# A change to a kernel

A Trainium2 kernel in Tile. Each change is traced through the code before it is run; then its result is given, and at the end why.

## The inputs

From the reference program:

~~~python
D_MODEL = 1024
BATCH = 1
SEQ = 1024
DEPTH = 1
DEC_BATCH = 8
DEC_SEQ = 8
PAST_LEN = 256
PAGE_SIZE = 128
RET_HEADS = 4
RET_DK = 128
RET_DV = 256
RET_QK = RET_HEADS * RET_DK
RET_V = RET_HEADS * RET_DV
RET_CHUNK = 128
ROPE_BASE = 10000.0
POOL_WINDOWS = (2, 4, 8, 16)
POOL_GROUPS = 4
POOL_GDIM = 128
POOL_WIDTH = POOL_GROUPS * POOL_GDIM
POOL_BUF = 15
NSA_HEADS = 8
NSA_KV_HEADS = 2
NSA_GROUP = NSA_HEADS // NSA_KV_HEADS
NSA_DH = 64
NSA_WIDTH = NSA_HEADS * NSA_DH
NSA_KV = NSA_KV_HEADS * NSA_DH
L_CMP = 32
L_SEL = 64
N_SEL = 16
WINDOW = 512
Q_BLOCK = 128
FORCE_SCORE = 1e4
N_BUCKETS = 32
MAX_DIST = 128
EPS = 1e-6
IN_SIZES = (RET_QK, RET_QK, RET_V, RET_V,
            POOL_WIDTH, POOL_WIDTH,
            NSA_WIDTH, NSA_KV, NSA_KV, NSA_KV, NSA_KV, NSA_KV, NSA_KV, 3 * NSA_HEADS, NSA_WIDTH,
            3 * D_MODEL)
D_IN = sum(IN_SIZES)
kernel_name = "hybrid_retention_pool_nsa_decoder_step"
~~~

The reference program's inputs, by name, type and shape:

~~~text
x_prompt: float32 [1, 1024, 1024]
x_sample: float32 [8, 8, 1024]
state_ret: float32 [1, 8, 4, 128, 256]
state_pool: float32 [1, 8, 15, 512]
cache_win: float32 [1, 8, 256, 2, 2, 64]
cache_cmp: float32 [1, 20, 128, 2, 2, 64]
cache_sel: float32 [1, 20, 128, 2, 2, 64]
page_table: int32 [8, 2]
norm_gain: float32 [1, 1024]
w_in: float32 [1, 1024, 8984]
w_pool: float32 [1, 4, 128, 128]
pool_scale: float32 [1, 512]
pe_cmp: float32 [1, 32, 2, 2, 64]
w_ck: float32 [1, 64, 64]
w_cv: float32 [1, 64, 64]
w_br_a: float32 [1, 1024, 1024]
w_br_b: float32 [1, 512, 1024]
w_br_c: float32 [1, 512, 1024]
w_out: float32 [1, 1024, 1024]
rel_bias: float32 [32, 8]
final_gain: float32 [1024]
~~~

## The kernel

This version passes the check below. Parts that the changes do not touch are left out, as marked.

~~~python
import math
from collections import deque
from itertools import chain, islice
from contextlib import ExitStack, contextmanager, nullcontext
import numpy as np
import concourse.bass as bass
import concourse.tile as tile
from concourse import mybir
F32 = mybir.dt.float32
F16 = mybir.dt.float16
BF16 = mybir.dt.bfloat16
I32 = mybir.dt.int32
AF = mybir.ActivationFunctionType
ALU = mybir.AluOpType
PSUM = bass.MemoryType.PSUM
DRAM = bass.MemoryType.DRAM
P = 128
# ... lines 18 to 31 left out
R_PJ, R_SA, R_SB = 3, 3, 2
# ... lines 33 to 59 left out
def shape_constants():
# ... lines 61 to 101 left out
    for g, w in enumerate((2, 4, 8, 16)):
# ... lines 103 to 105 left out
class Kern:
    def __init__(self, ctx, tc, d, stage=99):
        self.tc = tc
        self.nc = tc.nc
        self.d = d
        self.ctx = ctx
        self.stage = stage
        self.n = 0
        self.wq = tc.nc.sync
        self.wn, self.wp3 = {}, None
        self.post = None
        self.marks = {}
    def nm(self, s):
        self.n += 1
        return f"{s}_{self.n}"
    @contextmanager
    def behind(self):
        with ExitStack() as es:
            for x in list(self.marks.values()):
                es.enter_context(self.tc.issue_after(x.ins))
            yield
    def pool(self, es, name, bufs=1, space=None, side=None):
        kw = {"reuse_waits": "tile"}
        if space is not None:
            kw["space"] = space
        if side is not None:
            kw["side"] = side
        return es.enter_context(self.tc.tile_pool(name=name, bufs=bufs, **kw))
    def run(self):
        ctx = self.ctx
        right = ExitStack()
        self.setup(ctx)
        with ExitStack() as es:
            self.kvstore(es)
            with ExitStack() as e1:
                self.phase_kv(e1)
            rp = self.pool(right, "gate", side="right")
            self.ga = rp.tile([P, 8, NG, 2, 32], F16, tag="ga", name="ga", bufs=1)
            self.rp = rp
            self.gc = rp.tile([P, 4, NG, 2, 32], F16, tag="gc", name="gc", bufs=1)
            with ExitStack() as e1:
                sp = self.pool(e1, "attw", bufs=2)
                ps = self.pool(e1, "aps", bufs=1, space=PSUM)
                self.pjb = A_PJ
                self.wq = self.nc.scalar
# ... lines 151 to 158 stand in the diff
                    deque(fill, 0)
                self.eq = self.nc.sync
        with ExitStack() as eo:
            self.smc = self.pool(eo, "smc")
            self.pjb = R_PJ
            with ExitStack() as es:
                self.psb, ppj, psa = [self.pool(es, x, bufs=1, space=PSUM) for x in ("rpsb", "rppj", "rpsa")]
                self.retention(es, ppj, psa, right)
            self.gbp = self.pool(right, "gbp", side="right")
            self.gb = self.gbp.tile([P, 4, NG, 2, 32], F16, tag="gb", name="gb", bufs=1)
            with ExitStack() as es:
                psb, ps, pst = [self.pool(es, x, bufs=1, space=PSUM) for x in ("spsb", "sppj", "spst")]
                sp = self.pool(es, "smp", bufs=1)
                pool = self.pooling(es, ps, pst)
                next(pool)
                with self.behind():
                    self.sample_attention(sp, psb, pst)
                next(pool, None)
                self.out_weights(self.pool(es, "wout"))
        with ExitStack() as es:
            self.output(es)
        right.close()
        if self.post:
            self.post(self)
    def wtile(self, shape, dtype, tag):
        n = self.wn[tag] = self.wn.get(tag, -1) + 1
        if self.wp3 and n % 3 == 2:
            return self.wp3.tile(shape, dtype, tag=tag, name=self.nm(tag), bufs=1)
        return self.wp.tile(shape, dtype, tag=tag, name=self.nm(tag), bufs=2)
    def wsplit(self, hi, lo, raw):
        nc = self.nc
        a = nc.scalar.activation(hi, raw, AF.Copy, scale=WS)
        b = nc.vector.scalar_tensor_tensor(lo, raw, WS, hi, op0=ALU.mult, op1=ALU.subtract)
        return {"ACT": a, "DVE": b}
    def load_c(self, *srcs, out=None):
        nc = self.nc
        raw = self.wtile([P, 1024], F32, "raw")
        o = 0
        for src in srcs:
            n = src.shape[0]
            self.loaded = self.wq.dma_start(raw[:, o:o + n].rearrange("p (k c) -> p k c", c=P),
                                            src.rearrange("(k p) c -> p k c", p=P))
            o += n
# ... lines 202 to 204 left out
    def load_t(self, pool, cols, tag, bufs, out=None, spare=(), between=None):
        nc = self.nc
        n = sum(x[1] for x in cols)
# ... lines 208 to 227 left out
    def load_r(self, pool, h):
        hi, lo = [pool.tile([P, 8, 512], F16, tag="rw" + x, name=self.nm("rw" + x), bufs=2) for x in "hl"]
        w = self.d["w_in"][0]
        for k in range(8):
            raw = self.wtile([P, 1024], F32, "raw")
            r = slice(k * P, k * P + P)
# ... lines 234 to 248 left out
            self.marks["PE"] = nc.tensor.matmul(out, xl, hi[:, k, c0:c0 + n], start=False, stop=(k == 7))
    def cols2(self, out, xh, xl, hi, lo, c0, n):
        nc = self.nc
        n2 = n // 2
        for k in range(8):
            for a, b, c in ((xh, hi, 0), (xh, lo, 1), (xl, hi, 2)):
                for s in range(2):
                    cs = slice(c0 + s * n2, c0 + s * n2 + n2)
# ... lines 257 to 278 left out
        nc, d = self.nc, self.d
        self.cp = self.pool(es, "const")
        self.pp = self.pool(es, "persist")
        self.wp = self.pool(es, "wpipe")
        self.dr = self.pool(es, "scratch", space=DRAM)
        cp = self.cp
        self.ident = cp.tile([P, P], F32, name="ident")
        self.id16 = cp.tile([P, P], F16, name="id16")
        self.a4 = cp.tile([P, 4], F32, name="a4")
        self.half = cp.tile([P, 1], F32, name="half")
        nc.vector.memset(self.half, -0.5)
        self.xh = self.pp.tile([P, 8, NTOK], F16, tag="xh", name="xh", bufs=1)
        self.xl = self.pp.tile([P, 8, NTOK], F16, tag="xl", name="xl", bufs=1)
    def load_x(self, xp, t):
        nc, d = self.nc, self.d
        x = xp.tile([P, 1024], F32, tag="x", name=self.nm("x"), bufs=2)
        src = d["x_sample"].rearrange("b t c -> (b t) c") if t == 8 else d["x_prompt"][0, t * P:(t + 1) * P, :]
        if t == 0:
            nc.sync.dma_start(x[:, :512], src[:, :512])
            nc.sync.dma_start(x[:, 512:], src[:, 512:])
        else:
            nc.sync.dma_start(x[:self.tm(t)], src)
        return x
    def norm_first(self, xp, ps):
        nc, d = self.nc, self.d
        x = self.load_x(xp, 0)
        nc.sync.dma_start(self.ident, d["c_ident"])
        gcol = xp.tile([P, 8], F32, name="gcol", bufs=1)
        nc.sync.dma_start(gcol, d["gain_cols"])
        xs = xp.tile([P, 1024], F32, tag="xs", name=self.nm("xs"), bufs=2)
        ss = xp.tile([P, 2], F32, tag="ss", name=self.nm("ss"), bufs=2)
        nc.scalar.activation(xs[:, :512], x[:, :512], AF.Square, accum_out=ss[:, 0:1])
        nc.vector.tensor_tensor_reduce(out=xs[:, 512:], in0=x[:, 512:], in1=x[:, 512:], scale=1.0, scalar=0.0,
                                       op0=ALU.mult, op1=ALU.add, accum_out=ss[:, 1:2])
        nc.vector.tensor_tensor(ss[:, 0:1], ss[:, 0:1], ss[:, 1:2], op=ALU.add)
        self.rsqrt(ss[:, 1:2], ss[:, 0:1], 1.0 / 1024)
        dg = xp.tile([P, P], F32, name="dg", bufs=1)
        nc.vector.tensor_scalar(dg, self.ident, ss[:, 1:2], None, op0=ALU.mult)
        self.first = []
        for q in range(2):
            tp = ps.tile([P, 4, P], F32, tag="tk", name=self.nm("tp"), bufs=2)
            for k in range(4):
                kk = q * 4 + k
                nc.tensor.matmul(tp[:, k, :], x[:, kk * P:(kk + 1) * P], dg, start=True, stop=True)
# ... lines 323 to 328 stand in the diff
            self.first.append(dict(self.marks))
    def norm_tile(self, xp, ps, gain, t, x=None):
        nc, d = self.nc, self.d
        m = self.tm(t)
        if x is None:
            x = self.load_x(xp, t)
        xs = xp.tile([P, 1024], F32, tag="xs", name=self.nm("xs"), bufs=2)
        ss = xp.tile([P, 2], F32, tag="ss", name=self.nm("ss"), bufs=2)
        nc.scalar.activation(xs[:m], x[:m], AF.Square, accum_out=ss[:m, 0:1])
        self.rsqrt(ss[:m, 1:2], ss[:m, 0:1], 1.0 / 1024)
        nc.vector.scalar_tensor_tensor(xs[:m], x[:m], ss[:m, 1:2], gain[:m], op0=ALU.mult, op1=ALU.mult)
        if t >= N_DMA:
            xd = xp.tile([P, 2, 1024], F16, tag="xd", name=self.nm("xd"), bufs=1)
            nc.scalar.copy(xd[:m, 0], xs[:m])
            nc.vector.tensor_tensor(xd[:m, 1], xs[:m], xd[:m, 0], op=ALU.subtract)
            for a, dst in enumerate((self.xh, self.xl)):
                nc.sync.dma_start_transpose(dst[:, :, t * P:t * P + m], xd[:m, a])
            return
        for q in range(2):
            tp = ps.tile([P, 4, P], F32, tag="tk", name=self.nm("tp"), bufs=2)
            for k in range(4):
                kk = q * 4 + k
                nc.tensor.transpose(tp[:, k, :m], xs[:m, kk * P:(kk + 1) * P], self.ident[:m, :m])
            hi = self.xh[:, q * 4:q * 4 + 4, t * P:t * P + m]
            lo = self.xl[:, q * 4:q * 4 + 4, t * P:t * P + m]
            nc.scalar.copy(hi, tp[:, :, :m])
            nc.vector.tensor_tensor(lo, tp[:, :, :m], hi, op=ALU.subtract)
    def rsqrt(self, out, ss, scale):
        nc = self.nc
        m = out.shape[0]
        nc.vector.tensor_scalar(out, ss, scale, 1e-6, op0=ALU.mult, op1=ALU.add)
        nc.gpsimd.tensor_tensor(out, out, self.half[:m], op=ALU.pow)
    def kvstore(self, es):
        self.ac = self.pool(es, "attc")
        ac = self.ac
        self.vst = ac.tile([P, 8, 2, 2, 2, 64], F16, name="vst")
        self.kcst = ac.tile([P, 2, 2, 32], F16, name="kcst")
        self.vbd = ac.tile([P, 2, 2, 4, 64], F16, name="vbd")
        self.lnb = ac.tile([P, 1], F32, name="lnb")
        self.cfar = ac.tile([P, 8], F32, name="cfar")
        self.gate = ac.tile([P, 8, 24], F32, name="gate")
        self.wmask = ac.tile([P, P], BF16, name="wmask")
        self.idb = ac.tile([P, P], BF16, name="idb")
        ak = self.pool(es, "attk")
        self.kst = ak.tile([P, 8, 1024], F16, name="kst")
        self.qst = ak.tile([P, 8, 1024], F16, name="qst")
        ab = self.pool(es, "attb")
        self.tnear = ab.tile([P, 8, 256], F32, name="tnear")
        self.tcmp = ab.tile([P, 8, 60], F32, name="tcmp")
        pp = self.pp
        self.kns = pp.tile([P, 4, 64], F16, name="kns")
        self.vns = pp.tile([P, 2, 2, 64], F16, name="vns")
        self.qsd = self.dr.tile([P, 2, 8, 64], F16, name="qsd")
        self.gates = pp.tile([P, 4, 3], F32, name="gates")
        self.pm = pp.tile([P, 2], F32, name="pm")
# ... lines 384 to 396 stand in the diff
            nc.sync.dma_start(oh[s], d["c_onehot"][:, s * 512:s * 512 + 512])
        for s in range(4):
            nc.tensor.matmul(pt[32 * s:32 * s + 32], rb, oh[s], start=True, stop=True, tile_position=(0, 32 * s))
        bt = bp.tile([P, 512], F32, name="bt", bufs=1)
        nc.vector.tensor_copy(bt, pt)
        for s in range(4):
            nc.sync.dma_start(self.btab[:, s * 512:s * 512 + 512], bt[32 * s:32 * s + 8])
        wm = bp.tile([P, P], F32, name="wm", bufs=1)
        nc.sync.dma_start(wm, d["c_wmask"])
        nc.vector.tensor_copy(self.wmask, wm)
        with self.behind():
            nc.vector.tensor_copy(self.idb, self.ident)
        nc.vector.memset(self.lnb, LN_PS)
        cf = bp.tile([P, 8], F32, name="cf", bufs=1)
        nc.sync.dma_start(cf, d["rel_bias"][31:32, :].broadcast_to([P, 8]))
        nc.vector.tensor_scalar(self.cfar, cf, 8.0, None, op0=ALU.mult)
        nc.vector.tensor_copy(self.tcmp[:, :, 0:22], self.cfar[:, :, None].to_broadcast([P, 8, 22]))
        nc.vector.memset(self.tcmp[:, :, 32:60], NEG)
        for c in range(4):
            tr = bp.tile([P, 2, 289], F32, tag="tr", name=self.nm("tr"), bufs=1)
            nc.sync.dma_start(tr, self.bt_ap(Y0 - 127 + 2 * c * NY, [[1, P], [NY, 2], [1, 289]]))
            nc.gpsimd.tensor_copy(self.tnear[:, 2 * c:2 * c + 2], tr[:, :, 255::-1])
            nc.gpsimd.tensor_copy(self.tcmp[:, 2 * c:2 * c + 2, 22:32], tr[:, :, 288::-32])
    def cmp_weights(self, bp, ps):
        nc, d = self.nc, self.d
        pe = bp.tile([32, 256], F32, name="pe", bufs=1)
        nc.sync.dma_start(pe, d["pe_cmp"][0].rearrange("l a g d -> l (a g d)"))
        pt = ps.tile([P, 2], F32, tag="cm", name="pmps")
        for a in range(2):
            nc.tensor.matmul(pt[:, a:a + 1], pe[:, a * P:(a + 1) * P], self.a4[:32, 0:1], start=True, stop=True)
        nc.vector.tensor_copy(self.pm, pt)
        for g in range(2):
            for r in range(2):
                nc.sync.dma_start(self.wckd[g * 64:(g + 1) * 64, r, :], d["w_ck"][0])
            nc.sync.dma_start(self.wcvd[g * 64:(g + 1) * 64, :], d["w_cv"][0])
    def bt_ap(self, off, ap):
        b = self.btab[:, :]
        return bass.AP(tensor=b.tensor, offset=b.offset + off, ap=ap)
    def phase_kv(self, es):
        nc, d = self.nc, self.d
        wk = self.pool(es, "kvw")
        kp = self.pool(es, "kvp", bufs=2)
# ... lines 439 to 444 stand in the diff
                x = self.load_x(kp, 1)
                nc.sync.dma_start(gain, d["gain_rows"])
                with self.behind():
                    self.norm_tile(kp, ps, gain, 1, x)
        nq = [wk.tile([P, 8, 512], F16, name="nq" + x) for x in "hl"]
        spare = [x.rearrange("p k c -> p (k c)").bitcast(F32)[:, o:o + 1024] for x in nq for o in (0, 1024)]
        kh, kl = self.load_t(wk, [(C_KV, 792)], "kv", 1, spare=spare, between=between)
        cmt = kp.tile([P, 2, 32], F32, name="cmt", bufs=1)
        nc.sync.dma_start(self.a4, d["c_a4"])
        with self.behind():
            nc.vector.tensor_copy(self.id16, self.ident)
        for n in range(NT + 1):
            if n == 0:
                qh, ql = self.load_t(wk, [(C_NQ, 512)], "nq", 1, out=nq)
            if n + 2 < NT:
                self.norm_tile(kp, ps, gain, TILES[n + 2])
            if n == 0:
                self.cmp_weights(bp, ps)
            if n < NT:
                kvz = self.kv_tile(kp, bp, ps, kh, kl, TILES[n])
            if n:
                self.q_tile(kp, ps, qh, ql, TILES[n - 1])
            if n == NT:
                self.cmp_prompt(kp, ps, cmt)
            if n < NT and TILES[n] < 8:
# ... lines 470 to 480 stand in the diff
                    self.wng = self.load_c(d["w_in"][0][:, C_NG:C_NG + P])
    def cmp_prompt(self, kp, ps, cmt):
        nc = self.nc
# ... lines 484 to 501 stand in the diff
        kvz = kp.tile([P, 792], F32, tag="kvz", name=self.nm("kvz"), bufs=2)
        pa = ps.tile([P, 512], F32, tag="pj", name=self.nm("pj"), bufs=3)
        self.proj_t(pa, kh, kl, t, 0, 512)
        self.evac(kvz, 0, pa, 512, m)
        pb = ps.tile([P, 512], F32, tag="pj", name=self.nm("pj"), bufs=3)
        self.proj_t(pb[:, :280], kh, kl, t, 512, 280)
        self.evac(kvz, 512, pb, 280, m)
        rows = slice(t * P, (t + 1) * P)
        if t < 8:
            dst = lambda n, r: od[n][0, 0, r].rearrange("s a g c -> s (a g c)")
            nc.gpsimd.dma_start(dst("o_cmp_p", rows), kvz[:, 0:256])
            nc.gpsimd.dma_start(dst("o_sel_p", rows), kvz[:, 256:512])
            if t >= 4:
                nc.gpsimd.dma_start(dst("o_win_p", slice(t * P - 512, t * P - 384)), kvz[:, 512:768])
        else:
            dst = lambda n: od[n][0].rearrange("b s a g c -> (b s) (a g c)")
            nc.gpsimd.dma_start(dst("o_cmp_s"), kvz[:64, 0:256])
            nc.gpsimd.dma_start(dst("o_sel_s"), kvz[:64, 256:512])
            for b in range(8):
                nc.gpsimd.dma_start(od["o_win_s"][0, b, 256:264].rearrange("s a g c -> s (a g c)"),
                                  kvz[b * 8:b * 8 + 8, 512:768])
        kd = kp.tile([P, 2, 2, 2, 2, 64], F16, tag="kd", name=self.nm("kd"))
        for br in range(2):
            kin = kvz[:m, 256 + 256 * br:384 + 256 * br].rearrange("p (g c) -> p g c", c=64)
            if t < 8:
                kin = kin[:, :, None, :].to_broadcast([m, 2, 2, 64])
                khi, klo = kd[:m, br, :, 0], kd[:m, br, :, 1]
            else:
                khi, klo = kd[:m, br, :, 0, 0], kd[:m, br, :, 0, 1]
            nc.scalar.copy(khi, kin)
            nc.vector.tensor_tensor(klo, kin, khi, op=ALU.subtract)
        tk = None if K_DMA <= t < 8 else ps.tile([P, 8, P], F16, tag="tk", name=self.nm("tk"), bufs=2)
        if tk is None:
            self.marks["SP"] = nc.sync.dma_start_transpose(self.kst[:, :, rows], kd.rearrange("p r g b a c -> p (r g b a c)"))
        elif t < 8:
            for c in range(8):
                nc.tensor.transpose(tk[:, c], kd[:, c // 4, (c // 2) % 2, c % 2].rearrange("p a c -> p (a c)"),
                                    self.id16)
            nc.vector.tensor_copy(self.kst[:, :, rows], tk)
        else:
            for c in range(4):
                nc.tensor.transpose(tk[:, c, :64], kd[:64, c // 2, c % 2, 0].rearrange("p a c -> p (a c)"),
                                    self.id16[:64, :64])
            nc.vector.tensor_copy(self.kns, tk[:, :4, :64])
        if t < 8:
            for br in range(2):
                vin = kvz[:, 384 + 256 * br:512 + 256 * br].rearrange("p (g c) -> p g c", c=64)
                nc.scalar.copy(self.vst[:, t, br, :, 0], vin)
                nc.vector.tensor_tensor(self.vst[:, t, br, :, 1], vin, self.vst[:, t, br, :, 0], op=ALU.subtract)
        else:
            for br in range(2):
                vin = kvz[:64, 384 + 256 * br:512 + 256 * br].rearrange("p (g c) -> p g c", c=64)
                vo = self.vns[br * 64:br * 64 + 64]
                vt = kp.tile([64, 2, 2, 64], F16, tag="vt", name=self.nm("vt"))
                nc.scalar.copy(vt[:, :, 0], vin)
                nc.vector.tensor_tensor(vt[:, :, 1], vin, vt[:, :, 0], op=ALU.subtract)
                nc.vector.tensor_copy(vo, vt)
        ge = kp.tile([P, 24], F32, tag="ge", name=self.nm("ge"))
# ... lines 560 to 563 left out
        else:
            gs = kp.tile([64, 24], F32, name="gs", bufs=1)
# ... lines 566 to 569 left out
            with nc.allow_non_contiguous_dma(reason="gates by (head, token) rows"):
# ... lines 571 to 578 left out
    def cmp_means(self, ps, kvz, cmt, t):
        nc = self.nc
        cmps = ps.tile([P, 2, 4], F32, tag="cm", name=self.nm("cm"))
        for a in range(2):
            nc.tensor.matmul(cmps[:, a, :], kvz[:, a * P:(a + 1) * P], self.a4, start=True, stop=True)
        for a in range(2):
            nc.vector.tensor_scalar(cmt[:, a, 4 * t:4 * t + 4], cmps[:, a, :], self.pm[:, a:a + 1], None, op0=ALU.add)
    def q_tile(self, kp, ps, qh, ql, t):
        nc = self.nc
        m = self.tm(t)
        rows = slice(t * P, (t + 1) * P)
        pq = ps.tile([P, 512], F32, tag="pj", name=self.nm("pj"), bufs=3)
        self.proj_t(pq, qh, ql, t, 0, 512)
        qs = kp.tile([P, 8, 2, 64], F16, tag="qs", name=self.nm("qs"))
# ... lines 593 to 597 left out
        else:
            qz = kp.tile([P, 1024], F32, tag="x", name="qz", bufs=2)[:64, :512]
            self.evac(qz, 0, pq, 512, m)
            qz = qz.rearrange("p (h c) -> p h c", c=64)
            nc.scalar.copy(qs[:64], qz[:, :, None, :].to_broadcast([64, 8, 2, 64]))
            qt = kp.tile([P, 8, 2, 64], F16, tag="qs8", name=self.nm("qs"), bufs=1)
            nc.vector.tensor_tensor(qt[:64, :, 0, :], qz, qs[:64, :, 0, :], op=ALU.subtract)
        if Q_DMA <= t < 8:
            nc.sync.dma_start_transpose(self.qst[:, :, rows], qs.rearrange("p h a c -> p (h a c)"))
# ... lines 607 to 610 left out
        if t < 8:
            nc.scalar.copy(self.qst[:, :, rows], tq)
            return
        qsts = kp.tile([P, 2, 8, 8, 8], F16, name="qsts", bufs=1)
        for h in range(8):
            nc.tensor.transpose(tq[:64, h, 64:], qt[:64, h, 0], self.id16[:64, :64])
        for a, r in ((0, P), (1, 64)):
            nc.scalar.copy(qsts[:r, a].rearrange("p b h t -> p h b t"),
# ... lines 619 to 654 left out
    def head_probs(self, i, r, sc, sp):
        nc = self.nc
        s, nm, l = sc
        ns, nw, np_ = self.cuts(i)
        turned = [None, None]
        for br, c0, d0, c1 in ((1, ns, ns, ns + nw), (0, 0, np_, ns)):
# ... lines 661 to 668 left out
            if w:
# ... lines 670 to 672 left out
                t = sp.tile([P, (10, 2 * max(ND))[br == 0], P], F16, tag=f"pt{br}", name=self.nm("pt"), bufs=NPT)
# ... lines 674 to 676 left out
    def head_values(self, i, g, r, s, turned, o, sp, ps):
# ... lines 678 to 682 left out
        for b0 in range(0, np_, 4):
# ... lines 684 to 689 left out
            nc.scalar.copy(ph[:, :n], tp[:, :n])
# ... lines 691 to 698 left out
    def cmp_attention(self, i, sp, ps):
        nc = self.nc
        rows = slice(i * P, i * P + P)
        s = ps.tile([P, 8, 32], F32, tag="s", name=self.nm("sc"), bufs=A_S)
        for h in range(8):
            for hl in range(2):
                nc.tensor.matmul(s[:, h, :], self.qst[:, h, rows], self.kcst[:, h // 4, hl, :],
# ... lines 706 to 720 left out
        nc.scalar.copy(pc[:, 0], tp)
        nc.vector.tensor_tensor(pc[:, 1], tp, pc[:, 0], op=ALU.subtract)
        o = ps.tile([P, 8, 64], F32, tag="tr", name=self.nm("oc"), bufs=A_TR)
        for g in range(2):
            vb = self.vbd[:, g].rearrange("p a h c -> p a (h c)")
# ... lines 726 to 735 left out
    def head_scores(self, i, g, r, sp, ps):
# ... lines 737 to 745 left out
        s = sp.tile([P, 1664], F32, tag="S", name=self.nm("S"), bufs=3)
# ... lines 747 to 775 left out
        nm = sp.tile([P, 2], F32, tag="nm", name=self.nm("nm"), bufs=4)
# ... lines 777 to 793 left out
    def head_out(self, i, g, ob, sp, ps):
# ... lines 795 to 798 left out
        self.gated(self.gc, slice(2 * g, 2 * g + 2), slice(4 * i, 4 * i + 4), tp, sp)
    def gated(self, dst, js, cs, src, pool, t=None):
# ... lines 801 to 805 left out
        if isinstance(src, list):
            for a in range(nj):
                for q in range(2):
                    cq = slice(32 * q, 32 * q + 32)
# ... lines 810 to 815 left out
        self.marks["ACT"] = nc.scalar.copy(dst[:, js, cs, 0, :], tv)
        self.marks["POOL"] = nc.gpsimd.tensor_tensor(dst[:, js, cs, 1, :], tv, dst[:, js, cs, 0, :], op=ALU.subtract)
    def silu_c(self, sp, dst, c0, ps, first=None):
# ... lines 819 to 823 left out
        for j in range(nj):
# ... lines 825 to 827 left out
            for s0, n in KSEG:
                pj = ps.tile([P, 512], F32, tag="pj", name=self.nm("pj"), bufs=self.pjb)
                for k in range(8):
                    self.proj_c(pj[:, :n], hi, lo, s0, n, range(k, k + 1))
# ... lines 832 to 834 left out
                nc.scalar.activation(th[:, :n], pj[:, :n], AF.Tanh, scale=1.0 / 128)
                o = f[:, j, s0:s0 + n]
                nc.vector.scalar_tensor_tensor(o, th[:, :n], 1.0, pj[:, :n], op0=ALU.add, op1=ALU.mult)
                yield
    def sample_prep(self, rp, ps):
        nc, d, sc = self.nc, self.d, self.smc
        ptab = rp.tile([P, 16], I32, name="ptab", bufs=1)
        pt = d["page_table"]
        nc.sync.dma_start(ptab, bass.AP(tensor=pt.tensor, offset=pt.offset, ap=[[0, P], [1, 16]]))
# ... lines 844 to 854 left out
        with nc.allow_non_contiguous_dma(reason="bias rows by head and token"):
            for b in range(2):
                pr = slice(b * 64, b * 64 + 64)
                nc.sync.dma_start(tr[pr, 0:256], self.bt_ap(Y0 + 1, [[NY, 8], [1, 8], [1, 256]]))
                nc.sync.dma_start(tr[pr, 256:264], self.bt_ap(Y0 - 7, [[NY, 8], [1, 8], [1, 8]]))
                for h in range(8):
                    pr2 = slice(b * 64 + h * 8, b * 64 + h * 8 + 8)
# ... lines 862 to 864 left out
        for b in range(2):
            pr = slice(b * 64, b * 64 + 64)
# ... lines 867 to 873 left out
        for c in range(18):
# ... lines 875 to 877 left out
            if c >= 2:
                raw = raws.pop(c - 2)
                cm = ps.tile([P, 2, 4], F32, tag="sa", name=self.nm("cms"), bufs=R_SA)
                for a in range(2):
                    nc.tensor.matmul(cm[:, a], raw[:, a * P:(a + 1) * P], self.a4, start=True, stop=True)
                for a in range(2):
                    nc.vector.tensor_scalar(cmts[:, a, 4 * c - 8:4 * c - 4], cm[:, a], self.pm[:, a:a + 1], None,
# ... lines 885 to 889 left out
        for g in range(2):
            gr = slice(g * 64, g * 64 + 64)
            kc = ps.tile([P, 64], F32, tag="sa", name=self.nm("kc"), bufs=R_SA)
            nc.tensor.matmul(kc, self.wckd[gr].rearrange("p a c -> p (a c)"), cmts[gr, 0, :], start=True, stop=True)
            nc.scalar.copy(kch[:, g], kc)
            nc.vector.tensor_copy(kcs[:64, g], kch[:64, g])
            nc.vector.tensor_tensor(kcs[64:, g], kc[64:], kch[64:, g], op=ALU.subtract)
            vc = ps.tile([64, 64], F32, tag="sa", name=self.nm("vc"), bufs=R_SA)
            nc.tensor.matmul(vc, cmts[gr, 1, :], self.wcvd[gr], start=True, stop=True)
            nc.scalar.copy(vcs[:, g, 0, :], vc)
            nc.vector.tensor_tensor(vcs[:, g, 1, :], vc, vcs[:, g, 0, :], op=ALU.subtract)
            yield
    def gather(self, out, name, c):
        rows = self.d[name][0].rearrange("n p a g c -> (n p) (a g c)")
        self.nc.gpsimd.indirect_dma_start(out=out, out_offset=None, in_=rows,
# ... lines 905 to 912 left out
    def sample_attention(self, sp, psb, ps):
# ... lines 914 to 919 left out
        for tt in range(4):
# ... lines 921 to 926 left out
            for b in range(2):
                kd = sp.tile([P, 4, 2, 2, 64], F16, tag="skd", name=self.nm("skd"))
                vo = vs[:, b].rearrange("p q r g a c -> p (q r) g a c")
                for c0, o in ((0, kd), (128, vo)):
                    x = raws[b][:, :, :, c0:c0 + 128].rearrange("p q r (g c) -> p (q r) g c", c=64)
                    nc.scalar.copy(o[:, :, :, 0], x)
# ... lines 933 to 936 left out
            for br in range(3):
                for a, kr in ((0, slice(0, P)), (1, slice(0, 64))):
                    fl = dict(start=(a == 0), stop=(a == 1))
                    for b in range(2):
                        for g in range(2):
                            r = slice(32 * (2 * b + g), 32 * (2 * b + g) + 32)
# ... lines 943 to 980 left out
            for dst, src in ((slice(0, 4), ta), (slice(4, 5), tb[:, 0:1])):
                nc.scalar.copy(ph[:, dst], src)
                nc.vector.tensor_tensor(pl[:, dst], src, ph[:, dst], op=ALU.subtract)
            nc.scalar.copy(ph[:64, 5], tb[:64, 1])
            nc.vector.tensor_tensor(pl[:64, 5], tb[:64, 1], ph[:64, 5], op=ALU.subtract)
            o = psb.tile([P, 2, 64], F32, tag="sb", name=self.nm("so"), bufs=2)
            for b in range(2):
                for g in range(2):
                    r = slice(32 * (2 * b + g), 32 * (2 * b + g) + 32)
# ... lines 990 to 1003 left out
            for b in range(2):
                c0 = (2 * tt + b) * 8
                for par in range(2):
                    pr = slice(par * 64, par * 64 + 64)
# ... lines 1008 to 1010 left out
        nc.scalar.copy(self.gc[:, :, 32:, 0, :], gt)
        nc.vector.tensor_tensor(self.gc[:, :, 32:, 1, :], gt, self.gc[:, :, 32:, 0, :], op=ALU.subtract)
    def retention(self, es, ps, psa, right):
# ... lines 1014 to 1016 left out
        rp = self.pool(es, "rp", bufs=2)
# ... lines 1018 to 1039 left out
        qm = rc.tile([P, 8, 32], F32, name="qm")
        nc.vector.memset(qm, 0.0)
        am = rc.tile([64, 2, P], F16, name="amp")
        nc.vector.memset(am, 0.0)
        env = (rope, mt, mts, rv, c2, seq16, qm, am, lg)
        steps = [(h, t) for h in range(4) for t in (0, 1, 2, 3, 8, 4, 5, 6, 7)]
        prep = self.sample_prep(rp, psa)
        live = []
        for n in range(len(steps) + NSTAGE):
            z = None
            if n < len(steps):
                h, t = steps[n]
                z = ps.tile([P, 512], F32, tag="pj", name=self.nm("z"), bufs=self.pjb)
                self.proj_t(z, *w[h], t, 0, 512)
                if t == 2 and h < 3:
                    with self.behind():
                        w[h + 1] = self.load_r(rw, h + 1)
            for x in reversed(live):
                next(x, None)
            if z is not None:
                live.append(self.ret_tile(rp, psa, h, t, z, env))
            if n > 5:
                with self.behind():
                    next(prep, None)
            if n == len(steps) - 2:
                with self.behind():
                    self.raw0 = [self.sample_rows(self.smc, b) for b in range(2)]
        deque(self.early_gates(rp, ps, range(N_FILL, N_EARLY)), 0)
        self.wpu = {g: self.load_c(self.d["w_in"][0][:, C_PU + g * P:C_PU + g * P + P]) for g in POOL_ORDER[:2]}
    def early_gates(self, sp, ps, units):
        nc = self.nc
        load = lambda e: self.load_c(self.d["w_in"][0][:, C_MG + e * P:C_MG + (e + 1) * P])
        nxt = load(units[0])
        for e in units:
            hi, lo = nxt
            if e < units[-1]:
                nxt = load(e + 1)
            for s0, n in KSEG:
                pj = ps.tile([P, 512], F32, tag="pj", name=self.nm("eg"), bufs=self.pjb)
                for k in range(8):
                    self.proj_c(pj[:, :n], hi, lo, s0, n, range(k, k + 1))
                    if k < 7:
                        yield
                th = sp.tile([P, 384], F32, tag="th", name=self.nm("th"), bufs=1)
# ... lines 1084 to 1096 stand in the diff
                for a, x, y in T_SUMS:
                    nc.vector.tensor_tensor(f[:, a], f[:, x], f[:, y], op=ALU.subtract)
                nc.scalar.copy(o[:, :, 0], f)
                nc.vector.tensor_tensor(o[:, :, 1], f, o[:, :, 0], op=ALU.subtract)
                nc.sync.dma_start(self.txd[:, :, :, k, c0:c0 + 272], o)
                yield
    def ga_at(self, j):
        return self.ga, j
    def ret_tile(self, rp, ps, h, t, z, env):
        nc = self.nc
        rope, mt, mts, rv, c2, seq16, qm, amp, lg = env
        m = self.tm(t)
        k = 1 if t == 8 else 0
        if t == 0:
            for rows, ts, kk in ((P, slice(0, 4), 0), (P, slice(4, 8), 0), (64, slice(8, 9), 1)):
                nc.scalar.activation(rope[:rows, 1, ts], rope[:rows, 0, ts], AF.Copy, scale=rv[:rows, kk, 1, h:h + 1])
        zq = z[:m, 0:256].rearrange("p (a c) -> p a c", c=P)
        rot = rp.tile([P, 2, P], F32, tag="rot", name=self.nm("rot"), bufs=1)
        r2 = rp.tile([P, 2, P], F32, tag="r2", name=self.nm("r2"), bufs=1)
        pairs = lambda x: x.rearrange("p a (c t) -> p a c t", t=2)
        nc.vector.tensor_tensor(rot[:m], zq, rope[:m, :, t, 0, :], op=ALU.mult)
        nc.vector.tensor_tensor(pairs(r2[:m]), pairs(zq)[:, :, :, ::-1], pairs(rope[:m, :, t, 1, :]), op=ALU.mult)
        self.marks["DVE"] = nc.vector.tensor_tensor(rot[:m], rot[:m], r2[:m], op=ALU.add)
        vh = rp.tile([P, 256], F16, tag="vh", name=self.nm("vh"), bufs=3)
        vl = rp.tile([P, 256], F16, tag="vl", name=self.nm("vl"), bufs=3)
        if t < 8:
            nc.scalar.activation(vh, z[:, 256:], AF.Copy, scale=IWS)
            nc.vector.scalar_tensor_tensor(vl, z[:, 256:], IWS, vh, op0=ALU.mult, op1=ALU.subtract)
        else:
            v32 = rp.tile([P, 384], F32, tag="th", name=self.nm("v32"), bufs=1)[:64, :256]
            nc.scalar.activation(v32, z[64:, :256], AF.Copy, scale=IWS)
            nc.scalar.copy(vh[:64], v32)
            nc.vector.tensor_tensor(vl[:64], v32, vh[:64], op=ALU.subtract)
        rh = rp.tile([P, 4, P], F16, tag="rh", name=self.nm("rh"), bufs=4)
        self.marks["ACT"] = nc.scalar.copy(rh[:m, 0:2], rot[:m])
        self.marks["POOL"] = nc.gpsimd.tensor_tensor(rh[:m, 2:4], rot[:m], rh[:m, 0:2], op=ALU.subtract)
        qt = rp.tile([P, 4, P], F16, tag="qt", name=self.nm("qt"), bufs=3)
        self.marks["SP"] = nc.sync.dma_start_transpose(qt[:, :, :m], rh[:m].rearrange("p a c -> p (a c)"))
        qh, ql = qt[:, 0:2], qt[:, 2:4]
        kh, kl = rh[:, 1], rh[:, 3]
        s0 = [self.ret_load(rp, h, c) for c in range(4)] if t == 8 else None
        yield
        at = ps.tile([P, P], F32, tag="sa", name=self.nm("at"), bufs=R_SA)
# ... lines 1140 to 1143 left out
        if t < 8:
            ah = rp.tile([P, P], F16, tag="ah", name=self.nm("ah"))
            al = rp.tile([P, P], F16, tag="al", name=self.nm("al"))
            nc.scalar.copy(ah, am)
            nc.vector.tensor_tensor(al, am, ah, op=ALU.subtract)
        else:
            ah, al = amp[:, 0], amp[:, 1]
            av = am[:64, :64].rearrange("p (f j t) -> p j f t", j=4, t=8)
            nc.scalar.copy(self.padded(ah), av)
# ... lines 1153 to 1169 left out
        nc.scalar.copy(ob, o)
# ... lines 1171 to 1184 left out
    def ret_out(self, rp, h, t, to):
# ... lines 1186 to 1192 left out
        self.gated(ga, slice(j, j + 2), slice(4 * t, 4 * t + self.tm(t) // 32), src, rp, out)
# ... lines 1194 to 1198 left out
    def ret_state(self, rp, pu, h, t, state, k, v, gd):
        nc = self.nc
        self.mm3(pu, k, v, True, True)
        s = rp.tile([P, 256], F32, tag="S", name=self.nm("S"))
# ... lines 1203 to 1206 left out
        if t == 7:
            out = rp.tile([P, 256], F32, tag="S", name=self.nm("So"))
# ... lines 1209 to 1213 left out
        nc.scalar.copy(sh, s)
# ... lines 1215 to 1220 left out
    def ret_sample(self, rp, ps, h, o, qm, qh, ql, k, v, seq16, g8, states):
# ... lines 1222 to 1225 left out
        for f in range(2):
            r = slice(32 * f, 32 * f + 32)
            km = rp.tile([96, 4, P], F16, tag="km", name=self.nm("km"))
            vm = rp.tile([96, 256], F16, tag="vm", name=self.nm("vm"))
            for i, (a, b) in enumerate(((0, 0), (1, 0), (0, 1))):
                ri = slice(32 * i, 32 * i + 32)
                nc.vector.tensor_tensor(km[ri], k[a][r, None, :].to_broadcast([32, 4, P]),
                                        seq16[r, :, None].to_broadcast([32, 4, P]), op=ALU.mult)
                nc.scalar.copy(vm[ri], v[b][r])
# ... lines 1235 to 1245 left out
    def pooling(self, es, ps, pst):
        nc, d = self.nc, self.d
        bp = self.pool(es, "plc")
        wp = self.pool(es, "plw", bufs=2)
        wpl = bp.tile([P, 4, P], F32, name="wpl")
        nc.sync.dma_start(wpl, d["w_pool"][0].rearrange("g c e -> c g e"))
        psc = bp.tile([P, 4], F32, name="psc")
# ... lines 1253 to 1255 left out
        pcnt = bp.tile([P, 4, 16], F32, name="pcnt")
        nc.sync.dma_start(pcnt, d["c_pcnt"])
        sb = bp.tile([120, 512], F32, name="sb")
        nc.sync.dma_start(sb, d["state_pool"][0].rearrange("b s c -> (b s) c"))
        op = bp.tile([15, 512], F32, name="op")
        os_ = bp.tile([120, 512], F32, name="os")
# ... lines 1262 to 1271 left out
    def pool_sums(self, g, wp, ps, pst, pcnt, sb, op, os_):
# ... lines 1273 to 1278 left out
        for s0, n in KSEG:
            pj = ps.tile([P, 512], F32, tag="pj", name=self.nm("pj"), bufs=3)
            self.proj_c(pj[:, :n], hi, lo, s0, n)
            m = min(n, 1024 - s0)
            nc.scalar.activation(ue[:, 16 + s0:16 + s0 + m], pj[:, :m], AF.Copy, scale=IWS)
            if m < n:
                nc.scalar.activation(us[:, :, 15:23], pj[:, m:n].rearrange("p (b t) -> p b t", t=8), AF.Copy,
# ... lines 1286 to 1314 left out
    def pool_gate(self, g, wp, ps, pst, wpl, psc, dd):
        nc, d = self.nc, self.d
        hi, lo = self.load_c(d["w_in"][0][:, C_PG + g * P:C_PG + g * P + P])
        for s0, n in KSEG:
            pj = ps.tile([P, 512], F32, tag="pj", name=self.nm("pj"), bufs=3)
            self.proj_c(pj[:, :n], hi, lo, s0, n)
            th = wp.tile([P, 384], F32, tag="th", name=self.nm("th"), bufs=1)
            nc.scalar.activation(th[:, :n], pj[:, :n], AF.Tanh, scale=1.0 / 128)
            nc.vector.scalar_tensor_tensor(th[:, :n], th[:, :n], 1.0, pj[:, :n], op0=ALU.add, op1=ALU.mult)
# ... lines 1324 to 1327 left out
            cs = slice(s0 // 32, (s0 + n) // 32)
            tv = th[:, :n].rearrange("p (s c) -> p s c", c=32)
            nc.scalar.copy(self.gb[:, g, cs, 0, :], tv)
            nc.vector.tensor_tensor(self.gb[:, g, cs, 1, :], tv, self.gb[:, g, cs, 0, :], op=ALU.subtract)
    def load_pair(self, wq, src, c0, c1, queue=None, block=None, rooms=None):
# ... lines 1333 to 1335 left out
        for i, c in enumerate((c0, c1)):
# ... lines 1337 to 1344 left out
        s1, s2 = [wq.tile([P, 512], F32, tag="ws", name=self.nm("ws"), bufs=2)[:, :n] for _ in range(2)]
# ... lines 1346 to 1365 left out
    def store_pair(self, wq, i, c0, c1, raw):
        q = self.nc.scalar
        block = lambda: self.quarter(wq)[:, :512].bitcast(F16).rearrange("p (a c) -> p a c", a=2)
        for n, (_, t) in enumerate(self.load_pair(wq, self.d["w_br_a"][0], c0, c1, q, block, raw)):
            q.dma_start(self.wad[:, i, n], t.rearrange("p a k c -> p a (k c)"))
    def stored_pair(self, wq, i):
        for n, x in enumerate(("11", "12", "S2", "S1", "S3", "S4", "22")):
# ... lines 1373 to 1388 left out
    def strassen(self, ps, A, B, tgt, done, between):
# ... lines 1390 to 1407 left out
        for b, (c0, n) in zip(prod("11", "11"), HSEG):
            nc.scalar.copy(c21[:, c0:c0 + n], b)
# ... lines 1410 to 1421 left out
    def right_sums(self, wk, blk, kh, new):
        nc = self.nc
        def make():
            for k in range(kh):
                for c0, n in HSEG:
                    f = [x[:, o:o + n] for x in (self.quarter(wk), self.quarter(wk)) for o in (0, n)]
                    v = [x.rearrange("p (s c) -> p s c", c=32) for x in f]
                    bl = [blk(kk, t, c0, n) for kk, t in ((k, 0), (k, 1), (k + kh, 1), (k + kh, 0))]
# ... lines 1430 to 1433 left out
                    nc.scalar.copy(bl[1][0], v[0])
                    nc.vector.tensor_tensor(bl[1][1], v[0], bl[1][0], op=ALU.subtract)
                    for i, x in ((1, "T3"), (2, "T2"), (3, "T4")):
                        h, l = [new[x][:, a, k, c0:c0 + n] for a in range(2)]
                        nc.scalar.copy(h, f[i])
# ... lines 1439 to 1442 left out
    def factors(blk, kh, new):
        def factor(name, k, c0, n):
            if name in new:
                return [new[name][:, a, k, c0:c0 + n] for a in range(2)]
            kk, t = {"11": (0, 0), "T1": (0, 1), "21": (kh, 0), "22": (kh, 1)}[name]
            return blk(kk + k, t, c0, n)
# ... lines 1449 to 1456 left out
    def branch(self, ps, wb, src, ks, s0, n):
        nc = self.nc
        pb = ps.tile([P, 512], F32, tag="pg", name=self.nm("pb"), bufs=8)
        cs = slice(s0 // 32, (s0 + n) // 32)
        for q, k in enumerate(ks):
# ... lines 1462 to 1467 left out
    def output(self, es):
        nc, d = self.nc, self.d
        mp = self.pool(es, "mrg")
        ps = self.pool(es, "ops", bufs=1, space=PSUM)
# ... lines 1472 to 1476 left out
        with ExitStack() as e:
# ... lines 1478 to 1481 left out
            for a, x in enumerate(xs):
# ... lines 1483 to 1500 left out
            for p in pairs:
# ... lines 1502 to 1509 left out
                for i, j in enumerate(p):
                    for s0, n in ((0, 352), (352, 192), (544, 352), (896, 192)):
                        pb = self.branch(ps, wb, lambda q: (self.gb, q), range(4 * i, 4 * i + 4), s0, n)
                        t, c0 = divmod(s0, H)
                        nc.scalar.copy(acc[:, j, t, c0:c0 + n], pb)
            for gi, (_, _, p) in enumerate(jobs[:8]):
# ... lines 1516 to 1519 left out
                if gi >= 4:
                    wb = self.load_c(*[d["w_br_c"][0][:, j * P:j * P + P] for j in p],
                                     out=[self.wblock(wk).rearrange("p a (k c) -> p (a k) c", c=P) for _ in range(2)])
# ... lines 1523 to 1556 left out
            for p in pairs:
                pr = self.quarters(wk)
                q = {k: pr[k[0]][k[1]][:, :512] for k in ((0, 0), (0, 1), (1, 1), (1, 0))}
                def done(u, t):
# ... lines 1561 to 1565 left out
                    c = slice(512 if (u, t) == (0, 1) else 0, H)
# ... lines 1567 to 1584 left out
    def out_rows(self, ps, wk, mm, sx, wo, tb):
# ... lines 1586 to 1593 left out
        for j in range(4):
            b = {}
            for i, k in enumerate((j, j + 4)):
# ... lines 1597 to 1605 left out
        def rows(c0, n, prompt, sample):
# ... lines 1607 to 1610 left out
        tiles = [((0, c, P),) for c in range(0, 512, P)] + [((1, c, P),) for c in range(0, 512, P)]
        rest = ((0, 512, 32), (1, 512, 32))
        for parts in tiles + [rest]:
            w, o = [], 0
            for t, c0, n in parts:
                for (p0, k, x), (_, _, y) in zip(rows(t * H + c0, n, d["x_prompt"][0], xsamp),
                                                 rows(t * H + c0, n, d["o_y_p"][0], ysamp)):
                    w.append((slice(o + p0, o + p0 + k), x, y))
# ... lines 1619 to 1621 left out
        def take(parts, x):
            for pr, src, _ in where[parts]:
# ... lines 1624 to 1631 left out
        def prod(a, b, c, cq=slice(0, 512)):
# ... lines 1633 to 1642 left out
        def finish(parts, x, y, st, m, nq, scaled=None):
# ... lines 1644 to 1647 left out
            for q in (1, 0) if scaled else (0, 1):
                cq = slice(q * 512, q * 512 + 512)
# ... lines 1650 to 1653 left out
                for pr, _, yr in where[parts]:
# ... lines 1655 to 1658 left out
        def remainder():
            x, st = take(rest, xrest)
            y, m = result(), 64
            for q in range(2):
# ... lines 1663 to 1673 left out
                cq = slice(512 * q, 512 * q + 512)
# ... lines 1675 to 1681 left out
        for i, c in enumerate(order):
# ... lines 1683 to 1692 left out
        for i, c in enumerate(order):
# ... lines 1694 to 1714 left out
            for q, (c0, n) in enumerate(cuts):
                o = a1[:, c0:c0 + n]
                plus(o, prod("22", "T4", c, slice(c0, c0 + n)), o)
# ... lines 1718 to 1730 left out
def kernel(**inputs):
# ... lines 1732 to 1746 left out
    return tuple(np.asarray(r.results[0][name]) for name, _ in OUTS)
~~~

## The check

Each version is built for the chip and then run in the instruction-level simulator with its race detector on. The run must end, and the outputs must be finite and agree with the reference within bounds. A version can fail by a data race, a semaphore race, a deadlock, NaN or inf, wrong values, a read of memory that it has not written, or a refusal by the build. The simulator fills memory that was never written with NaN and refuses most reads of bytes that still belong to an earlier tile. Tile gives a tile its slot at its first write; tiles of one tag take their slots in the order in which the code first writes them, while other ready work may be reordered; a deadlock over slots is found when the kernel is built. The race detector takes semaphore waits and drains, with what follows from them, as order. Queue order serves between TensorE's matmuls and transposes, except in the row-tile case below; on another engine it does not order a compute instruction's write after an earlier compute instruction's read, whatever the distance. It also counts as data races, when nothing orders them, two engines on one PSUM bank and 32-partition quadrant, reads included; two matmuls from different row tiles of one tiling mode into one bank and quadrant; and two Pool instructions in which different Q7 cores both read or both write the same 16 partitions, the cores being counted from each operand's start partition. A wait on an engine's compute instruction covers its earlier compute instructions. Most reads of SBUF or PSUM bytes last written under another tensor's name are refused, padding included.

## Change 1, to the kernel above

~~~diff
--- before.py
+++ after.py
@@ -151,8 +151,12 @@
                 self.eq = self.nc.scalar
                 self.egd = self.dr.tile([8, P, NTOK], F32, name="egd")
                 self.cgd = self.dr.tile([8, P, NTOK], F32, name="cgd")
+                score = lambda: sp.tile([P, 1664], F32, tag="S", name=self.nm("sum"), bufs=3)
+                self.sums_room = lambda: (score()[:, :1088].rearrange("p (i c) -> p i c", i=4),
+                                          score()[:, :1088].bitcast(F16).rearrange("p (i a c) -> p i a c", i=4, a=2))
                 with self.behind():
                     deque(self.silu_c(sp, self.gc, C_NG, ps, self.wng), 0)
+                    deque(self.sums, 0)
                 fill = chain(self.silu_c(sp, self.ga, C_RG, ps), self.early_gates(sp, ps, range(N_FILL)))
                 self.prompt_attention(sp, ps, fill)
                 with self.tc.issue_after(self.after.ins):
@@ -323,6 +327,8 @@
             for k in range(4):
                 kk = q * 4 + k
                 self.marks["ACT"] = nc.scalar.activation(self.xh[:, kk, :P], tp[:, k], AF.Copy, scale=gcol[:, kk:kk + 1])
+            for k in range(4):
+                kk = q * 4 + k
                 self.marks["DVE"] = nc.vector.scalar_tensor_tensor(
                     self.xl[:, kk, :P], tp[:, k], gcol[:, kk:kk + 1], self.xh[:, kk, :P],
                     op0=ALU.mult, op1=ALU.subtract)
@@ -384,13 +390,12 @@
         self.wckd = pp.tile([P, 2, 64], F32, name="wckd")
         self.wcvd = pp.tile([P, 64], F32, name="wcvd")
         self.btab = self.dr.tile([8, NY], F32, name="btab")
-    def bias_tables(self, bp, ps):
+    def bias_tables(self, bp, pt):
         nc, d = self.nc, self.d
         rb = bp.tile([33, 32], F32, name="rb", bufs=1)
         nc.vector.memset(rb, 0.0)
         nc.vector.memset(rb[32:33, :], NEG)
         nc.sync.dma_start(rb[:32, :8], d["rel_bias"])
-        pt = ps.tile([P, 512], F32, tag="pj", name="btp", bufs=3)
         oh = []
         for s in range(4):
             oh.append(bp.tile([33, 512], F32, tag="oh", name=self.nm("oh"), bufs=4))
@@ -439,6 +444,7 @@
         bp = self.pool(es, "bp", bufs=2, side="right")
         ps = self.pool(es, "kps", bufs=1, space=PSUM)
         gain = kp.tile([P, 1024], F32, name="gain", bufs=1)
+        btp = ps.tile([P, 512], F32, name="btp")
         self.norm_first(kp, ps)
         def between(k):
             if k == 3:
@@ -470,11 +476,13 @@
                 with self.tc.issue_after(self.marks["PE"].ins):
                     self.cmp_means(ps, kvz, cmt, TILES[n])
             if n == 3:
-                self.bias_tables(bp, ps)
+                self.bias_tables(bp, btp)
             if n == 4:
-                sums = self.input_sums(kp)
+                self.sums_room = lambda: (kp.tile([P, 4, 272], F32, tag="rsf", name=self.nm("rsf"), bufs=1),
+                                          kp.tile([P, 4, 2, 272], F16, tag="rso", name=self.nm("rso")))
+                sums = self.sums = self.input_sums()
             with self.behind():
-                for _ in range((0, 0, 0, 0, 1, 2, 2, 2, 1, 0)[n]):
+                for _ in range((0, 0, 0, 0, 1, 2, 2, 0, 0, 0)[n]):
                     next(sums)
             if n == 7:
                 with self.behind():
@@ -484,18 +492,21 @@
         nc.vector.memset(self.vbd, 0.0)
         cmr = kp.tile([P, 4, 32], F32, name="cmr", bufs=1)
         nc.vector.tensor_copy(cmr, cmt[:, 1:2, :].to_broadcast([P, 4, 32]))
+        cc = ps.tile([P, 2, 96], F32, tag="kc", name=self.nm("kc"), bufs=1)
         for g in range(2):
             gr = slice(g * 64, g * 64 + 64)
-            kc = ps.tile([P, 32], F32, tag="kc", name=self.nm("kc"), bufs=2)
-            nc.tensor.matmul(kc, self.wckd[gr].rearrange("p a c -> p (a c)"), cmt[gr, 0, :], start=True, stop=True)
-            nc.scalar.copy(self.kcst[:, g, 0, :], kc)
-            nc.vector.tensor_tensor(self.kcst[:, g, 1, :], kc, self.kcst[:, g, 0, :], op=ALU.subtract)
-            vc = ps.tile([P, 64], F32, tag="kc", name=self.nm("vc"), bufs=2)
-            nc.tensor.matmul(vc, cmr[gr].rearrange("p a c -> p (a c)"), self.wcvd[gr], start=True, stop=True)
-            for r in range(4):
-                rr = slice(r * 32, r * 32 + 32)
-                nc.scalar.copy(self.vbd[rr, g, 0, r, :], vc[rr])
-                nc.vector.tensor_tensor(self.vbd[rr, g, 1, r, :], vc[rr], self.vbd[rr, g, 0, r, :], op=ALU.subtract)
+            nc.tensor.matmul(cc[:, g, :32], self.wckd[gr].rearrange("p a c -> p (a c)"), cmt[gr, 0, :], start=True,
+                             stop=True)
+            nc.tensor.matmul(cc[:, g, 32:], cmr[gr].rearrange("p a c -> p (a c)"), self.wcvd[gr], start=True, stop=True)
+        kc, vc = cc[:, :, :32], cc[:, :, 32:]
+        nc.scalar.copy(self.kcst[:, :, 0, :], kc)
+        for r in range(4):
+            rr = slice(r * 32, r * 32 + 32)
+            nc.scalar.copy(self.vbd[rr, :, 0, r, :], vc[rr])
+        nc.vector.tensor_tensor(self.kcst[:, :, 1, :], kc, self.kcst[:, :, 0, :], op=ALU.subtract)
+        for r in range(4):
+            rr = slice(r * 32, r * 32 + 32)
+            nc.vector.tensor_tensor(self.vbd[rr, :, 1, r, :], vc[rr], self.vbd[rr, :, 0, r, :], op=ALU.subtract)
     def kv_tile(self, kp, bp, ps, kh, kl, t):
         nc, od = self.nc, self.d
         m = self.tm(t)
@@ -1084,13 +1095,12 @@
                 nc.scalar.activation(th[:, :n], pj[:, :n], AF.Tanh, scale=1.0 / 128)
                 self.eq.dma_start(self.egd[e, :, s0:s0 + n], th[:, :n])
                 yield
-    def input_sums(self, rp):
+    def input_sums(self):
         nc = self.nc
         self.txd = self.dr.tile([P, 4, 2, 4, 544], F16, name="txd")
         for c0 in (0, 272):
             for k in range(4):
-                f = rp.tile([P, 4, 272], F32, tag="rsf", name=self.nm("rsf"), bufs=1)
-                o = rp.tile([P, 4, 2, 272], F16, tag="rso", name=self.nm("rso"))
+                f, o = self.sums_room()
                 for i, (kk, t) in enumerate(((k, 0), (k, 1), (k + 4, 1), (k + 4, 0))):
                     c = slice(t * 544 + c0, t * 544 + c0 + 272)
                     nc.vector.tensor_tensor(f[:, i], self.xh[:, kk, c], self.xl[:, kk, c], op=ALU.add)
~~~

### Trace

1. The hunks, in order.
- run: `sums_room` now hands out two views of tag "S" tiles in `sp` ([P,1664] F32, bufs=3); `deque(self.sums, 0)` drains the remaining sums after `silu_c`.
- norm_first: one loop becomes two; four ACT reads of `tp`, then four DVE reads.
- bias_tables: takes `pt` as an argument; one "pj" allocation is gone.
- phase_kv: new PSUM tile `btp` [P,512] F32 in pool "kps", its own tag.
- phase_kv loop: `sums_room` lambda on `kp`; `next(sums)` counts change from 1,2,2,2,1 to 1,2,2,0,0.
- cmp_prompt: four "kc" tiles (bufs=2) become one tile `cc` [P,2,96], bufs=1; all four matmuls come first, then ACT reads, then DVE reads.
- input_sums: `f, o` come from `self.sums_room()`.

2. PSUM space in "kps" (pool bufs=1). Each PSUM tile is padded to a bank. Before: pj 3, tk 2, cm 1, kc 2 = 8 banks. After: pj 3, tk 2, cm 1, kc 1, btp 1 = 8 banks. "tk" is 4×128×4 = 2048 bytes, or 8×128×2 = 2048 bytes; `btp` is 512×4 = 2048; `cc` is 2×96×4 = 768. The tag of `tq` is in lines left out; since the earlier version already held 8 banks, it is one of these tags. The total fits.

3. norm_first. For q=0, the ACT copies write `xh[:, 0..3, :P]` from `tp[:, k]`; the DVE instructions then read `tp[:, k]` and `xh[:, kk, :P]` and write `xl`. Do ACT and DVE meet on the bank of `tp`? Tile serializes two engines on one bank within a tensor, and each DVE instruction also waits for the `xh` slice it reads. The marks stored in `self.first` are still the last ACT and last DVE instruction of each q. Values are unchanged for q=0 and q=1.

4. bias_tables with `btp`. The matmuls `pt[32 * s:32 * s + 32], rb, oh[s]` with `tile_position=(0, 32 * s)` write all four quadrants, 512 columns each, with `start=True`. All have row position 0, so they are column tiles of one row tile on disjoint quadrants. `tensor_copy(bt, pt)` reads only what these wrote. `btp` is declared before `norm_first` but takes its slot at the first write at n=3, and no other tile shares its tag, so no slot cycle can form through it.

5. The sums generator. It yields once per (c0, k): 2×4 = 8 units. Earlier count 1+2+2+2+1 = 8. New count 1+2+2 = 5 inside phase_kv: (0,0..3) and (272,0). The other three, (272,1), (272,2), (272,3), run in `deque(self.sums, 0)`. `self.sums_room` is looked up at each unit, so the late units use the `sp` lambda and never touch the closed pool `kp`. `xh`, `xl` live in the persistent pool and `txd` in DRAM scratch, both still open.

6. Tag "S" slots. Each late unit takes two tiles: `f` first, `o` second. Unit 6 holds slots a and b. Unit 7 writes `f` into slot c; its `o` needs a release from unit 6, whose `f` is last read by `tensor_tensor(o[:, :, 1], f, o[:, :, 0])`, which depends on nothing in unit 7. Unit 8 follows the same pattern, and `head_scores` takes "S" tiles afterwards. `f` is written before `o` in code order, matching the allocation order. With bufs=3 and two live per unit, there is no cycle.

7. Shapes of the views. `f`: 1088 F32 = 4×272. `o`: 1088 F32 = 2176 F16 = 4×2×272. Both match the earlier tiles. All four `f[:, i]` are written by the adds; `o[:, :, 0]` and `o[:, :, 1]` are written before the DMA reads `o`. Columns 1088..1663 are never read under these names. SBUF use does not grow, since the tag size stays 1664×4 bytes.

8. cmp_prompt, operands by hand.
- g=0: `gr` = 0:64. First matmul: lhsT `wckd[0:64]` is [64,128], rhs `cmt[0:64, 0, :]` is [64,32], out `cc[:, 0, :32]`, columns 0..31, partitions 0..127. Second: lhsT `cmr[0:64]` [64,128], rhs `wcvd[0:64]` [64,64], out columns 32..95.
- g=1: `gr` = 64:128. Outputs `cc[:, 1, :32]`, columns 96..127, and `cc[:, 1, 32:]`, columns 128..191, again partitions 0..127.
The columns are disjoint. Each matmul has `start=True, stop=True`; the Trainium skill, page "PSUM — Partial Sum Buffer", states that a first matmul clears the written-bits and not the data, so with nothing accumulating the four results would survive.

9. Row tiles. The Trainium skill, page "TensorE: Matmul & The Clock Gate", states that the row position of a matmul follows the partition at which its operands start in SBUF. The g=0 pair starts at partition 0, the g=1 pair at partition 64; all four contract over 64 partitions and produce 128 output partitions. They are therefore two row tiles of one 64×128 tiling mode. All write the one 768-byte tile `cc`, so one bank, and all four quadrants.

10. Does anything order the g=1 matmuls after the g=0 matmuls? Between two TensorE instructions that write one tile Tile gives queue order only, and the check does not accept queue order across row tiles of one tiling mode into one bank and quadrant. An indirect order would need another engine to wait on a g=0 matmul and TensorE to wait on that engine. In the new code the first reader, `nc.scalar.copy(self.kcst[:, :, 0, :], kc)`, covers both g and so waits for the g=1 matmul; it cannot stand between them. The inputs of g=1 (`wckd`, `cmt`, `cmr`, `wcvd`) are produced without reference to the g=0 matmuls; `cmr` is one DVE copy ahead of the loop.

11. What the removed block supplied. With `tag="kc", bufs=2`, kc0 and vc0 took the two banks; kc1 could be written only after a release, which waits on the ACT and DVE reads of a g=0 tile, which wait on its matmul. That chain of semaphore waits ordered row tile 64 after row tile 0 on each bank. It went with the separate tiles. So the matmul into `cc[:, 0, 32:]` and the next one into `cc[:, 1, :32]` write one bank and quadrant from different row tiles with nothing between them. The skill's PSUM page names this case as a collision that software has to prevent, and the check counts it as a data race.

12. Readers of `cc`. ACT and DVE accesses to the bank are serialized by Tile within the tensor. `vc[rr]` is [32,2,64] against `vbd[rr, :, 0, r, :]` [32,2,64]; `kc` [P,2,32] against `kcst[:, :, 0, :]`. Each DVE instruction has one PSUM input. The `memset` of `vbd` still precedes these writes. These operands are legal and the values match the earlier form.

13. Weighing. Space, slots, shapes and the moved sums close in steps 2 to 7. One fault stands: the unordered row-tile matmuls into `cc` at n == NT in phase_kv, present on every schedule. It comes before the drained sums in the attention phase. The build is expected to succeed, and the run is forecast to stop on a data race at the first g=1 matmul in `cmp_prompt`.

Verdict before the run: it fails with a data race (chance of passing: 5 in 100).

### Result

The version failed with a data race.

~~~text
PsumBankConflict: PSUM bank conflict (core 0): PE WRITE(kc_154_1578) and the earlier PE WRITE(kc_154_1578) both use PSUM bank 7, partitions 0-31, and nothing orders them: the earlier instruction is PE instruction #1576 and engine PE is only synchronized with PE instructions through #1494. PSUM collision: two Tensor Engine matmuls from different row tiles (stationary operands at SBUF partitions 0 and 64, tiling mode 64x128) write the same PSUM bank quadrant (partitions 0-127 and 0-127) without ordering. The PE array runs different row tiles of one tiling mode concurrently; on trn2 this is NRT error 1004 (PSUM_COLLISION) at 4 or more fp32 columns per matmul and silently wrong sums at 1-2 columns.
Prior Instruction I-1580 :  PE Matmult out=[dt.float32@kc_154_1578_set+32:[[192, 128], [1, 64]]] in=[dt.float32@wcvd_100_set:[[64, 64], [1, 64]], dt.float32@cmr_1576_set:[[128, 64], [1, 128]]] start_tensor_calc=True stop_tensor_calc=True tile_size=(64, 128) tile_position=(0, 0) 
Current Instruction I-1581 :  PE Matmult wait:S[DMAHW2_49]>=48 out=[dt.float32@kc_154_1578_set+96:[[192, 128], [1, 32]]] in=[dt.float32@cmt_212_set+4096:[[64, 64], [1, 32]], dt.float32@wckd_99_set+8192:[[128, 64], [1, 128]]] start_tensor_calc=True stop_tensor_calc=True tile_size=(64, 128) tile_position=(64, 0) 
~~~

## Trying a fix

Steps 9 to 11 found this fault. I-1580 is the g=0 write of `cc[:, 0, 32:]` (offset 32, `tile_position=(0, 0)`), I-1581 the g=1 write of `cc[:, 1, :32]` (offset 96, position (64, 0)); both use bank 7, and PE is synchronized only through #1494.

~~~diff
--- before.py
+++ after.py
@@ -493,19 +493,21 @@
         cmr = kp.tile([P, 4, 32], F32, name="cmr", bufs=1)
         nc.vector.tensor_copy(cmr, cmt[:, 1:2, :].to_broadcast([P, 4, 32]))
-        cc = ps.tile([P, 2, 96], F32, tag="kc", name=self.nm("kc"), bufs=1)
+        cc = [ps.tile([P, 96], F32, tag=x, name=self.nm("kc"), bufs=1) for x in ("kc", "cm")]
         for g in range(2):
             gr = slice(g * 64, g * 64 + 64)
-            nc.tensor.matmul(cc[:, g, :32], self.wckd[gr].rearrange("p a c -> p (a c)"), cmt[gr, 0, :], start=True,
+            nc.tensor.matmul(cc[g][:, :32], self.wckd[gr].rearrange("p a c -> p (a c)"), cmt[gr, 0, :], start=True,
                              stop=True)
-            nc.tensor.matmul(cc[:, g, 32:], cmr[gr].rearrange("p a c -> p (a c)"), self.wcvd[gr], start=True, stop=True)
-        kc, vc = cc[:, :, :32], cc[:, :, 32:]
-        nc.scalar.copy(self.kcst[:, :, 0, :], kc)
-        for r in range(4):
-            rr = slice(r * 32, r * 32 + 32)
-            nc.scalar.copy(self.vbd[rr, :, 0, r, :], vc[rr])
-        nc.vector.tensor_tensor(self.kcst[:, :, 1, :], kc, self.kcst[:, :, 0, :], op=ALU.subtract)
-        for r in range(4):
-            rr = slice(r * 32, r * 32 + 32)
-            nc.vector.tensor_tensor(self.vbd[rr, :, 1, r, :], vc[rr], self.vbd[rr, :, 0, r, :], op=ALU.subtract)
+            nc.tensor.matmul(cc[g][:, 32:], cmr[gr].rearrange("p a c -> p (a c)"), self.wcvd[gr], start=True, stop=True)
+        for g in range(2):
+            nc.scalar.copy(self.kcst[:, g, 0, :], cc[g][:, :32])
+            for r in range(4):
+                rr = slice(r * 32, r * 32 + 32)
+                nc.scalar.copy(self.vbd[rr, g, 0, r, :], cc[g][rr, 32:])
+        for g in range(2):
+            nc.vector.tensor_tensor(self.kcst[:, g, 1, :], cc[g][:, :32], self.kcst[:, g, 0, :], op=ALU.subtract)
+            for r in range(4):
+                rr = slice(r * 32, r * 32 + 32)
+                nc.vector.tensor_tensor(self.vbd[rr, g, 1, r, :], cc[g][rr, 32:], self.vbd[rr, g, 0, r, :],
+                                        op=ALU.subtract)
     def kv_tile(self, kp, bp, ps, kh, kl, t):
         nc, od = self.nc, self.d
~~~

Each g now has its own bank, so each bank receives matmuls from one row tile only. The g=1 tile takes the one "cm" slot after the DVE reads of the last `cmps`, which wait on nothing in `cmp_prompt`, so no slot cycle forms. The total stays at 3+2+1+1+1 = 8 banks. The readers return to one g each, with the values of the earlier form. The remaining risk is a fault after n == NT that this stop hid, such as in the moved sums. Chance of passing: 88 in 100.

The patched version passed the check.

The run passed, which confirms that one bank per g removes the conflict and that the build takes the tile on "cm"; the patched version was not run on a chip. It cures the fault and keeps the matmuls first, but gives up the readers across both g: ten on ACT and ten on DVE, not five each. "from one row tile only" holds within `cmp_prompt`; `pmps` and `cmps` also write the "cm" bank, from partition 0, before its slot is released.

## Why change 1 failed

The deciding rule is in the message and on the Trainium skill's page "PSUM — Partial Sum Buffer": matmuls from different row tiles may not write one bank and quadrant at once, and software must order them. Before the change, the release waits of `tag="kc", bufs=2` kept the two row tiles apart on each bank. A chip is harmed too: at 4 or more fp32 columns the overlap raises error 1004, and these matmuls write 64 and 32.

The trace in hindsight. Steps 9 to 11 decided it and hold. The bank count of 8 in step 2 rested on left-out lines for the tag of `tq`, inferred from the earlier total; the build accepting the kernel settles that space. Step 7 does not mention the `T_SUMS` loop, whose indices are defined in left-out lines; the change does not touch it. The drained sums of steps 5 to 7 are kept in the patched version, so its run in the simulator supports those closures. Step 12's readers across both g were rewritten in the patched version, so no run to the end tested them.

To carry over. When PSUM tiles are merged to free a bank, read the SBUF start partition of the operands of every matmul that now writes the shared tile. Matmuls from different row tiles of one tiling mode that write the same quadrant need separate PSUM banks, or a semaphore chain or an explicit drain between them; disjoint columns do not suffice.
